# Differential-attention stage: exponent one step later, value products spread over the slot, probability tiles double-buffered by query pair

A Trainium2 kernel in raw Bass, reviewed for correctness before it was run.

## The reference

~~~python
import math
import jax, jax.numpy as jnp
from jax import lax
import numpy as np
D_MODEL = 1024
BATCH = 1
SEQ = 1024
DEPTH = 1
N_META = 16
BLOCK_Q = 128
HEAD_DIM = 64
N_HEADS_DIFF = 8
DIFF_V_DIM = 2 * HEAD_DIM
D_QK_DIFF = 2 * N_HEADS_DIFF * HEAD_DIM
D_DIFF = N_HEADS_DIFF * DIFF_V_DIM
N_HEADS_SB = 16
D_SB = N_HEADS_SB * HEAD_DIM
D_FF = 4 * D_MODEL
ROPE_THETA = 10000.0
EPS = 1e-6
IN_SIZES = [D_QK_DIFF, D_QK_DIFF, D_DIFF, D_SB, D_SB, D_SB, D_MODEL, D_MODEL]
D_IN = sum(IN_SIZES)
kernel_name = "hybrid_diffattn_stickbreaking_gated"
def lambda_init_fn(layer_idx):
    return 0.8 - 0.6 * math.exp(-0.3 * layer_idx)
def rmsnorm(x, g):
    xf = x.astype(jnp.float32)
    y = xf * lax.rsqrt(jnp.mean(xf * xf, axis=-1, keepdims=True) + EPS)
    return (y * g.astype(jnp.float32)).astype(x.dtype)
def rope(x, pos):
    d = x.shape[-1]
    inv = ROPE_THETA ** (-jnp.arange(0, d, 2, dtype=jnp.float32) / d)
    ang = pos.astype(jnp.float32)[:, None] * inv[None, :]
    cos, sin = jnp.cos(ang), jnp.sin(ang)
    xf = x.astype(jnp.float32)
    x1, x2 = xf[..., : d // 2], xf[..., d // 2:]
    out = jnp.concatenate([x1 * cos - x2 * sin, x2 * cos + x1 * sin], axis=-1)
    return out.astype(x.dtype)
def block_bounds():
    bounds = [(0, N_META)]
    for s in range(0, SEQ, BLOCK_Q):
        bounds.append((N_META + s, N_META + min(SEQ, s + BLOCK_Q)))
    return bounds
def diff_attn_block(qa, ka, va, lam, start, end):
    B = qa.shape[0]
    tq = end - start
    s = jnp.einsum('bhqd,bhkd->bhqk', qa[:, :, start:end], ka[:, :, :end]).astype(jnp.float32)
    s = s / math.sqrt(HEAD_DIM)
    causal = jnp.arange(start, end)[:, None] >= jnp.arange(end)[None, :]
    p = jax.nn.softmax(jnp.where(causal, s, -jnp.inf), axis=-1)
    p = p.reshape(B, N_HEADS_DIFF, 2, tq, end)
    a = p[:, :, 0] - lam * p[:, :, 1]
    return jnp.einsum('bhqk,bhkd->bhqd', a.astype(va.dtype), va[:, :, :end])
def stick_breaking_block(qb, kb, vb, start, end):
    z = jnp.einsum('bhqd,bhkd->bhqk', qb[:, :, start:end], kb[:, :, :end]).astype(jnp.float32)
    z = z / math.sqrt(HEAD_DIM)
    strict = jnp.arange(end)[None, :] < jnp.arange(start, end)[:, None]
    log_1m = jnp.where(strict, jax.nn.log_sigmoid(-z), 0.0)
    rcum = lax.cumsum(log_1m, axis=3, reverse=True)
    excl = jnp.concatenate([rcum[..., 1:], jnp.zeros_like(rcum[..., :1])], axis=-1)
    log_a = jax.nn.log_sigmoid(z) + excl
    a = jnp.where(strict, jnp.exp(log_a), 0.0)
    return jnp.einsum('bhqk,bhkd->bhqd', a.astype(vb.dtype), vb[:, :, :end])
def setup_inputs(seed: int = 0) -> dict:
    key = jax.random.key(seed)
    ks = jax.random.split(key, 16)
    nrm = jax.random.normal
    f32 = jnp.float32
    return {
        "x": nrm(ks[0], (BATCH, SEQ, D_MODEL), f32),
        "meta_tokens": nrm(ks[1], (N_META, D_MODEL), f32),
        "norm_mix_g": 1.0 + 0.02 * nrm(ks[2], (DEPTH, D_MODEL), f32),
        "w_in": nrm(ks[3], (DEPTH, D_MODEL, D_IN), f32) * D_MODEL ** -0.5,
        "lambda_q1": 0.1 * nrm(ks[4], (DEPTH, HEAD_DIM), f32),
        "lambda_k1": 0.1 * nrm(ks[5], (DEPTH, HEAD_DIM), f32),
        "lambda_q2": 0.1 * nrm(ks[6], (DEPTH, HEAD_DIM), f32),
        "lambda_k2": 0.1 * nrm(ks[7], (DEPTH, HEAD_DIM), f32),
        "subln_g": 1.0 + 0.02 * nrm(ks[8], (DEPTH, DIFF_V_DIM), f32),
        "w_out_a": nrm(ks[9], (DEPTH, D_DIFF, D_MODEL), f32) * D_DIFF ** -0.5,
        "w_out_b": nrm(ks[10], (DEPTH, D_SB, D_MODEL), f32) * D_SB ** -0.5,
        "w_out": nrm(ks[11], (DEPTH, D_MODEL, D_MODEL), f32) * D_MODEL ** -0.5,
        "norm_mlp_g": 1.0 + 0.02 * nrm(ks[12], (DEPTH, D_MODEL), f32),
        "w_up": nrm(ks[13], (DEPTH, D_MODEL, D_FF), f32) * D_MODEL ** -0.5,
        "w_down": nrm(ks[14], (DEPTH, D_FF, D_MODEL), f32) * D_FF ** -0.5,
        "norm_final_g": 1.0 + 0.02 * nrm(ks[15], (D_MODEL,), f32),
    }
def reference(x, meta_tokens, norm_mix_g, w_in, lambda_q1, lambda_k1, lambda_q2, lambda_k2,
              subln_g, w_out_a, w_out_b, w_out, norm_mlp_g, w_up, w_down, norm_final_g):
    B = x.shape[0]
    meta = jnp.broadcast_to(meta_tokens.astype(x.dtype)[None], (B, N_META, D_MODEL))
    h = jnp.concatenate([meta, x], axis=1)
    L = h.shape[1]
    pos = jnp.arange(L, dtype=jnp.int32)
    split_idx = list(np.cumsum(IN_SIZES)[:-1])
    bounds = block_bounds()
    for layer in range(DEPTH):
        lam_init = lambda_init_fn(layer)
        hn = rmsnorm(h, norm_mix_g[layer])
        proj = hn @ w_in[layer]
        qa, ka, va, qb, kb, vb, ga, gb = jnp.split(proj, split_idx, axis=-1)
        qa = rope(qa.reshape(B, L, 2 * N_HEADS_DIFF, HEAD_DIM).transpose(0, 2, 1, 3), pos)
        ka = rope(ka.reshape(B, L, 2 * N_HEADS_DIFF, HEAD_DIM).transpose(0, 2, 1, 3), pos)
        va = va.reshape(B, L, N_HEADS_DIFF, DIFF_V_DIM).transpose(0, 2, 1, 3)
        qb = qb.reshape(B, L, N_HEADS_SB, HEAD_DIM).transpose(0, 2, 1, 3)
        kb = kb.reshape(B, L, N_HEADS_SB, HEAD_DIM).transpose(0, 2, 1, 3)
        vb = vb.reshape(B, L, N_HEADS_SB, HEAD_DIM).transpose(0, 2, 1, 3)
        lam = (jnp.exp(jnp.sum(lambda_q1[layer].astype(jnp.float32) * lambda_k1[layer].astype(jnp.float32)))
               - jnp.exp(jnp.sum(lambda_q2[layer].astype(jnp.float32) * lambda_k2[layer].astype(jnp.float32)))
               + lam_init)
        outs_a, outs_b = [], []
        for (s0, e0) in bounds:
            outs_a.append(diff_attn_block(qa, ka, va, lam, s0, e0))
            outs_b.append(stick_breaking_block(qb, kb, vb, s0, e0))
        oa = jnp.concatenate(outs_a, axis=2)
        ob = jnp.concatenate(outs_b, axis=2)
        oa = rmsnorm(oa, subln_g[layer]) * (1.0 - lam_init)
        oa = oa.transpose(0, 2, 1, 3).reshape(B, L, D_DIFF)
        ob = ob.transpose(0, 2, 1, 3).reshape(B, L, D_SB)
        ua = oa @ w_out_a[layer]
        ub = ob @ w_out_b[layer]
        merged = jax.nn.sigmoid(ga) * ua + jax.nn.sigmoid(gb) * ub
        h = h + merged @ w_out[layer]
        hm = rmsnorm(h, norm_mlp_g[layer])
        h = h + jnp.square(jax.nn.relu(hm @ w_up[layer])) @ w_down[layer]
    h = rmsnorm(h, norm_final_g)
    return h[:, N_META:]
_drawn_inputs = setup_inputs
def setup_inputs(seed=0):
    import zlib
    import numpy as np
    out = dict(_drawn_inputs(seed))
    spreads = {}
    factors = {'norm_mix_g': 3.14,
     'lambda_k1': 4.285,
     'lambda_q2': 4.548,
     'subln_g': 18.262,
     'norm_mlp_g': 10.147,
     'norm_final_g': 22.929}
    for name, (base, spread) in spreads.items():
        noise = np.random.default_rng([zlib.crc32(name.encode()), seed]).standard_normal(out[name].shape)
        drawn = base * np.exp(spread * noise) if base else spread * noise
        out[name] = __import__('jax').numpy.asarray(drawn.astype(out[name].dtype))
    for name, factor in factors.items():
        out[name] = (out[name] * factor).astype(out[name].dtype)
    return out
~~~

## The kernel before

This version passed the check below.

Parts that the change does not touch are left out, as marked.

~~~python
from contextlib import ExitStack
import math
import numpy as np
import concourse.bass as bass
from concourse import mybir
F32 = mybir.dt.float32
F32R = mybir.dt.float32r
ALU = mybir.AluOpType
ACT = mybir.ActivationFunctionType
AXX = mybir.AxisListType.X
P = 128
BANK = 512
D = 1024
KT = D // P
META = 16
SEQ = 1024
L = META + SEQ
HD = 64
UNITS = 8
D_FF = 4 * D
EPS = 1e-6
LAM_INIT = 0.8 - 0.6 * math.exp(-0.3 * 0)
SCALE = 1.0 / math.sqrt(HD)
NEG = -1.0e30
ROPE_THETA = 10000.0
QA_COL, KA_COL, VA_COL = 0, D, 2 * D
QB_COL, KB_COL, VB_COL = 3 * D, 4 * D, 5 * D
GA_COL, GB_COL = 6 * D, 7 * D
Q_CHUNKS = [(META, 512), (META + 512, 512)]
K_CHUNKS = [(0, 352), (352, 344), (696, 344)]
QT = SEQ // P
KEY_TILES = QT + 1
def words(ap):
    return ap.bitcast(F32)
class Scratch:
# ... lines 36 to 44 left out
    def sb(self, name, shape, dt=F32):
        return self.ctx.enter_context(self.nc.sbuf_tensor(name, shape, dt))
    def sem(self, name):
        self.used.append(self.nc.alloc_semaphore(name))
# ... lines 49 to 51 left out
def stage_norm(nc, ps, x, meta, norm_g, ident, hn_hi, hn_lo):
    with Scratch(nc) as s:
# ... lines 54 to 70 left out
        with nc.Block() as block:
# ... lines 72 to 115 left out
            def _(pe):
                for n, (kt, c0, w, tiles) in enumerate(groups):
                    if n >= 8:
                        pe.wait_ge(lo_done, n - 7)
                    pe.wait_ge(scaled, order.index(tiles[-1]) + 1)
                    for i, t in enumerate(tiles):
                        m = META if t == QT else P
                        mm = pe.transpose(ps[n % 8][:, i * P:i * P + m], xt[0:m, t, kt * P:(kt + 1) * P],
                                          ident[0:m, 0:m])
                    mm.then_inc(turned, 1)
def product3(pe, bank, w_hi, w_lo, x_hi, x_lo, kts, first=True, last=True):
    for n, kt in enumerate(kts):
# ... lines 128 to 131 left out
def stage_channels(nc, ps, tag, w_in, cols, chunk_lists, hn_hi, hn_lo, rope, store, gate=None):
    chunks = [(w, t0, n) for w in range(2) for (t0, n) in chunk_lists[w]]
    C = len(chunks)
    first_of = [0, len(chunk_lists[0])]
    wv = w_in.rearrange("(k p) n -> p k n", p=P)
    with Scratch(nc) as s:
# ... lines 138 to 156 left out
        with nc.Block() as block:
# ... lines 158 to 190 left out
            def _(act):
                def split(u, w):
                    act.wait_ge(w_loaded[w], u * 16 + 16)
                    act.wait_ge(mm_done, u * C + (first_of[w] + len(chunk_lists[w])))
                    act.activation(w_hi[w][:, :, :], w_raw[w][:, :, :], ACT.Copy).then_inc(w_hi_done[w], 1)
                def swap(u, c):
# ... lines 197 to 291 left out
            def _(pe):
                bank_free = cos_done if rope else (hi_done if gate else lo_done)
                def body(u, first):
                    for c, (w, t0, n) in enumerate(chunks):
# ... lines 296 to 299 left out
                        mm = product3(pe, ps[c][:, 0:n],
                                      lambda k: w_hi[w][:, k, :], lambda k: w_lo[w][:, k, :],
                                      lambda k: hn_hi[:, k, t0:t0 + n], lambda k: hn_lo[:, k, t0:t0 + n], range(KT))
                        mm.then_inc(mm_done, 1)
                body(0, True)
                with pe.Fori(1, UNITS) as u:
                    body(u, False)
def stage_values(nc, ps, w_in, hn_hi, hn_lo, v_dram):
    T = QT + 1
    GROUPS = 2
    UPG = BANK // P
    with Scratch(nc) as s:
# ... lines 312 to 322 left out
        with nc.Block() as block:
# ... lines 324 to 377 left out
            def _(pe):
                def body(n, first):
                    for t in range(T):
# ... lines 381 to 383 left out
                        elif t == 0 and not first:
                            pe.wait_ge(lo_done, n * T)
                        elif not first:
                            pe.wait_ge(lo_done, n * T - T + t + 1)
                        for k in range(KT):
# ... lines 389 to 392 left out
                            pe.matmul(ps[t % 8][0:m, :], hn_lo[:, k, t0:t0 + m], w_hi[:, k, :],
                                      start=False, stop=False)
                            mm = pe.matmul(ps[t % 8][0:m, :], hn_hi[:, k, t0:t0 + m], w_hi[:, k, :],
                                           start=False, stop=(k == KT - 1))
                        mm.then_inc(mm_done, 1)
                body(0, True)
                with pe.Fori(1, 2 * GROUPS) as n:
                    body(n, False)
def score_chunks(i):
    w = META + P * (i + 1)
    return {1: [(0, w)], 2: [(0, w // 2), (w // 2, w - w // 2)], 3: K_CHUNKS}[-(-w // BANK)]
def turn_groups(i):
    tiles = list(range(i + 2))
    return [tiles[n:n + 4] for n in range(0, len(tiles), 4)]
CHUNKS_BEFORE = [sum(len(score_chunks(j)) for j in range(i)) for i in range(QT + 1)]
GROUPS_BEFORE = [sum(len(turn_groups(j)) for j in range(i)) for i in range(QT + 1)]
CPU = 2 * CHUNKS_BEFORE[QT]
GPH = GROUPS_BEFORE[QT]
def key_col(tile):
    return 0 if tile == 0 else META + P * (tile - 1)
def chunk_no(i, h, c):
    return 2 * CHUNKS_BEFORE[i] + h * len(score_chunks(i)) + c
def interleave(a, b):
    out, used = [], 0
    for n, x in enumerate(a):
        out.append(x)
        upto = (n + 1) * len(b) // len(a)
        out += b[used:upto]
        used = upto
    return out
def slot_order(chunks, groups):
    half = len(chunks) // 2
    g = len(groups) // 2
    return (interleave([("chunk", c) for c in chunks[:half]], [("group", x) for x in groups[:g]]),
            interleave([("chunk", c) for c in chunks[half:]], [("group", x) for x in groups[g:]]))
class UnitBuffers:
    def __init__(self, s, tag, v_parts):
        self.v_parts = v_parts
        self.LOADS = 2 + 8 + 2 * len(v_parts)
        self.q = [[s.sb(f"{tag}_q{p}{h}", [P, SEQ], F32R) for h in range(2)] for p in range(2)]
        self.k = [[[s.sb(f"{tag}_k{p}{h}{x}", [P, L], F32R) for x in range(2)] for h in range(2)] for p in range(2)]
        self.v = [s.sb(f"{tag}_v{p}", [P, KEY_TILES, 2 * P], F32R) for p in range(2)]
        self.loaded = s.sems(f"{tag}_loaded", 2)
    def zero_meta(self, dve, done):
        for p in range(2):
            dve.memset(self.v[p][:, 0, :].bitcast(F32), 0.0).then_inc(done, 1)
    def load(self, sp, u, p, q_dram, k_dram, v_dram, v_unit0):
        for h in range(2):
# ... lines 441 to 444 left out
        for a, b, n in self.v_parts:
            sp.dma_start(words(self.v[p][0:META, 0, b:b + n]),
                         v_dram[u + v_unit0, 0:META, a:a + n]).then_inc(self.loaded[p], 16)
            sp.dma_start(words(self.v[p][:, 1:KEY_TILES, b:b + n]),
                         v_dram[u + v_unit0, META:L, a:a + n].rearrange("(j p) c -> p j c", p=P)).then_inc(self.loaded[p], 16)
def stage_diff(nc, ps, q_dram, k_dram, v_dram, o_dram, lams, subln_g, ident, ident_r, mask_r):
    LAG, MIX_LAG, RING = 3, 2, 4
    S_BANKS, T_BANKS, PV_BANK, SUM_BANK = ps[0:4], ps[4:6], ps[6], ps[7]
    with Scratch(nc) as s:
        ub = UnitBuffers(s, "d", [(0, 0, HD), (3 * HD, HD, HD), (HD, P, P)])
        probs = s.sb("d_probs", [P, RING, 2, L])
        at_hi, at_lo = s.sb("d_at_hi", [P, KEY_TILES, 2 * P], F32R), s.sb("d_at_lo", [P, KEY_TILES, 2 * P], F32R)
        mx = s.sb("d_mx", [P, RING, 2, 4])
        neg_max = s.sb("d_neg_max", [P, RING, 2])
        row_sum = s.sb("d_row_sum", [P, RING, 2])
        weight = s.sb("d_weight", [P, RING, 2])
        coef = s.sb("d_coef", [P, RING])
        o_raw = s.sb("d_o_raw", [P, SEQ])
        o_sq = s.sb("d_o_sq", [P, BANK])
# ... lines 464 to 476 left out
        inverted, coef_done, scaled, mixed = s.sem("d_inverted"), s.sem("d_coef_done"), s.sem("d_scaled"), s.sem("d_mixed")
        turned, at_hi_done, at_lo_done = s.sem("d_turned"), s.sem("d_at_hi_done"), s.sem("d_at_lo_done")
        pv_done, o_copied, squared, summed = s.sem("d_pv_done"), s.sem("d_o_copied"), s.sem("d_squared"), s.sem("d_summed")
        normed = s.sem("d_normed")
        o_chain, o_hi_done, o_lo_done = s.sem("d_o_chain"), s.sem("d_o_hi_done"), s.sem("d_o_lo_done")
        o_stored = s.sems("d_o_stored", 2)
        def slot(i, j):
            chunks = [] if i is None else [(h, c) + kc for h in range(2) for c, kc in enumerate(score_chunks(i))]
            groups = [] if j is None else list(enumerate(turn_groups(j)))
            if not chunks:
                return [], [("group", g) for g in groups]
            return slot_order(chunks, groups)
        def run(eng, unit, flush):
            unit(0, 0, 0, True)
            unit(0, 1, 1, False)
            with eng.Fori(1, UNITS // 2) as v:
                unit(v, 0, v * 2, False)
                unit(v, 1, v * 2 + 1, False)
            flush(UNITS - 1)
        with nc.Block() as block:
            @block.sync
            def _(sp):
                for n, l in enumerate(lams):
                    sp.dma_start(lam_in[:, n, :], l).then_inc(small_loaded, 16)
                sp.dma_start(g8[:, :], subln_g.rearrange("o p -> p o"), allow_slow_non_contiguous=True).then_inc(small_loaded, 16)
# ... lines 502 to 504 left out
                def stores(u):
                    for half in range(2):
                        sp.wait_ge(o_lo_done, u * 2 + (half + 3))
                        for x, src in enumerate((o_hi, o_lo)):
                            sp.dma_start(o_dram[x, bass.ds(u * P, P), half * BANK:(half + 1) * BANK],
                                         words(src[:, half, :])).then_inc(o_stored[half], 16)
                with sp.Fori(0, UNITS // 2 - 1) as v:
                    for p in range(2):
                        sp.wait_ge(pv_done, (v * 2 + (p + 1)) * 4 + 1)
                        ub.load(sp, v * 2 + (p + 2), p, q_dram, k_dram, v_dram, 0)
                        stores(v * 2 + p)
                for p in range(2):
                    stores(UNITS - 2 + p)
                for half in range(2):
                    sp.wait_ge(o_stored[half], 32 * (UNITS + 1))
            @block.tensor
            def _(pe):
                def score(p, u, i, h, c, k0, n):
                    no = chunk_no(i, h, c)
                    bank = S_BANKS[no % 4]
                    pe.wait_ge(copied, u * CPU + (no + 1))
                    q = ub.q[p][h][:, i * P:(i + 1) * P]
                    last = c == len(score_chunks(i)) - 1
                    pe.matmul(bank[:, 0:n], q, ub.k[p][h][1][:, k0:k0 + n], start=True, stop=False)
                    mm = pe.matmul(bank[:, 0:n], q, ub.k[p][h][0][:, k0:k0 + n], start=False, stop=not last)
                    if last:
                        mm = pe.matmul(bank[:, n - P:n], ident_r[:, :], mask_r[:, :], start=False, stop=True)
                    mm.then_inc(scored, 1)
                def turn(u, i, n, tiles):
                    no = GROUPS_BEFORE[i] + n
                    if n == 0:
                        pe.wait_ge(mixed, u * QT + (i + 1))
                    pe.wait_ge(at_lo_done, u * GPH + (no + 1))
                    for x, t in enumerate(tiles):
                        mm = pe.transpose(T_BANKS[no % 2][:, x * P:(x + 1) * P],
                                          probs[:, i % RING, 0, key_col(t):key_col(t) + P], ident[:, :])
                    mm.then_inc(turned, 1)
                def values(p, u, sp_):
                    pe.wait_ge(at_lo_done, u * GPH + (2 + GROUPS_BEFORE[2 * sp_ + 2]))
                    pe.wait_ge(o_copied, u * 4 + (sp_ + 1))
                    n_t = 2 * sp_ + 3
                    for t in range(n_t):
                        q0 = P if t == n_t - 1 else 0
                        v_hi, v_lo = ub.v[p][:, t, 0:P], ub.v[p][:, t, P:2 * P]
                        o = PV_BANK[:, q0:2 * P]
                        pe.matmul(o, v_lo, at_hi[:, t, q0:2 * P], start=(t == 0), stop=False)
                        pe.matmul(o, v_hi, at_lo[:, t, q0:2 * P], start=False, stop=False)
                        mm = pe.matmul(o, v_hi, at_hi[:, t, q0:2 * P], start=False, stop=(t == n_t - 1))
                    mm.then_inc(pv_done, 1)
                def sums(u, half):
                    pe.wait_ge(squared, u * 2 + (half + 1))
                    pe.wait_ge(o_lo_done, u * 2 + (half + 2))
                    pe.matmul(SUM_BANK[:, :], ones[:, :], o_sq[:, :], start=True, stop=True).then_inc(summed, 1)
                def step(p, u, i, lp, lu, j):
                    halves = slot(i, j)
                    if not halves[0] and j is not None and j % 2 == 0 and j > 0:
                        values(lp, lu, j // 2 - 1)
                    for half, items in enumerate(halves):
                        for n, (kind, x) in enumerate(items):
                            if kind == "chunk":
                                score(p, u, i, *x)
                            else:
                                turn(lu, j, *x)
                            if half == 0 and n == 0 and j is not None and j % 2 == 0 and j > 0:
                                values(lp, lu, j // 2 - 1)
                    if j == QT - 1:
                        values(lp, lu, 3)
                    if j == 5:
                        sums(lu, 0)
                def unit(v, p, u, first):
                    pe.wait_ge(ub.loaded[p], (v + 1) * (16 * ub.LOADS))
                    for i in range(QT):
                        if i >= LAG:
                            step(p, u, i, p, u, i - LAG)
                        elif first:
                            step(p, u, i, p, u, None)
                        else:
                            step(p, u, i, 1 - p, u - 1, QT - LAG + i)
                        if i == LAG and not first:
                            sums(u - 1, 1)
                def flush(u):
                    for j in range(QT - LAG, QT):
                        step(0, 0, None, u % 2, u, j)
                    sums(u, 1)
                pe.wait_ge(prep, 5)
                run(pe, unit, flush)
            @block.vector
            def _(dve):
                def copy_scores(u, i, h, c, k0, n):
                    r, no = i % RING, chunk_no(i, h, c)
                    dve.wait_ge(scored, u * CPU + (no + 1))
                    if c:
# ... lines 597 to 600 left out
                def shift(u, i, h):
                    r, c = i % RING, len(score_chunks(i)) - 1
                    dve.wait_ge(copied, u * CPU + (chunk_no(i, h, c) + 5))
                    dve.tensor_scalar(neg_max[:, r, h:h + 1], mx[:, r, h, c:c + 1], -SCALE, None,
                                      ALU.mult).then_inc(shifted, 1)
                def invert(u, i, h):
                    r = i % RING
                    dve.wait_ge(exped, (u * QT + i) * 2 + (h + 1))
                    dve.reciprocal(weight[:, r, h:h + 1], row_sum[:, r, h:h + 1]).then_inc(inverted, 1)
# ... lines 610 to 613 left out
                def mix(u, i):
                    r, w = i % RING, META + P * (i + 1)
                    dve.wait_ge(coef_done, u * QT + (i + 1))
                    dve.wait_ge(scaled, u * QT + (i + 1))
                    dve.scalar_tensor_tensor(out=probs[:, r, 0, 0:w], in0=probs[:, r, 1, 0:w],
                                             scalar=coef[:, r:r + 1], in1=probs[:, r, 0, 0:w],
                                             op0=ALU.mult, op1=ALU.add).then_inc(mixed, 1)
                def low(u, i, n, tiles):
                    no = GROUPS_BEFORE[i] + n
                    m, q0 = len(tiles), (i % 2) * P
                    dve.wait_ge(at_hi_done, u * GPH + (no + 1))
                    dve.tensor_tensor(at_lo[:, tiles[0]:tiles[0] + m, q0:q0 + P],
                                      T_BANKS[no % 2][:, 0:m * P].rearrange("p (t c) -> p t c", c=P),
                                      at_hi[:, tiles[0]:tiles[0] + m, q0:q0 + P],
                                      ALU.subtract).then_inc(at_lo_done, 1)
                def square(u, half):
                    dve.wait_ge(o_copied, u * 4 + (2 * half + 3))
                    dve.tensor_tensor(o_sq[:, :], o_raw[:, half * BANK:(half + 1) * BANK],
                                      o_raw[:, half * BANK:(half + 1) * BANK], ALU.mult).then_inc(squared, 1)
                def normalise(u, half):
# ... lines 634 to 638 left out
                    dve.wait_ge(o_stored[half], u * 32 + 32)
                    dve.tensor_tensor(o_lo[:, half, :], o_norm[:, :], o_hi[:, half, :], ALU.subtract).then_inc(o_lo_done, 1)
                def step(u, i, mu, m, lu, j):
                    for half, items in enumerate(slot(i, j)):
                        if m is not None:
                            invert(mu, m, half)
                        for kind, x in items:
                            if kind == "chunk":
                                copy_scores(u, i, *x)
                            else:
                                low(lu, j, *x)
                        if i is not None:
                            shift(u, i, half)
                    if m is not None:
                        mix(mu, m)
                    if j == 4:
                        square(lu, 0)
                    if j == 5:
                        normalise(lu, 0)
                def unit(v, p, u, first):
                    for i in range(QT):
                        m = (u, i - MIX_LAG) if i >= MIX_LAG else (u, None) if first else (u - 1, QT - MIX_LAG + i)
                        j = (u, i - LAG) if i >= LAG else (u, None) if first else (u - 1, QT - LAG + i)
                        step(u, i, *m, *j)
                        if i == LAG and not first:
                            square(u - 1, 1)
                        if i == LAG + 1 and not first:
                            normalise(u - 1, 1)
                def flush(u):
                    for j in range(QT - LAG, QT):
                        m = j + LAG - MIX_LAG
                        step(u, None, u, m if m < QT else None, u, j)
                    square(u, 1)
                    normalise(u, 1)
                ub.zero_meta(dve, prep)
                dve.memset(ones[:, :], 1.0).then_inc(prep, 1)
                dve.memset(eps[:, :], EPS).then_inc(prep, 1)
                dve.wait_ge(small_loaded, 16 * 5)
# ... lines 677 to 686 left out
                dve.wait_ge(lam_spread, 1)
                dve.sem_inc(copied, 4)
                dve.sem_inc(at_lo_done, 2)
                dve.sem_inc(o_lo_done, 2)
                run(dve, unit, flush)
            @block.scalar
            def _(act):
                def exp(u, i, h):
                    r, w = i % RING, META + P * (i + 1)
                    act.wait_ge(shifted, (u * QT + i) * 2 + (h + 1))
                    act.activation(probs[:, r, h, 0:w], probs[:, r, h, 0:w], ACT.Exp, bias=neg_max[:, r, h:h + 1],
                                   scale=SCALE, accum_out=row_sum[:, r, h:h + 1]).then_inc(exped, 1)
                def high(u, i, n, tiles):
                    no = GROUPS_BEFORE[i] + n
                    m, q0 = len(tiles), (i % 2) * P
                    if n == 0 and i % 2 == 0:
                        act.wait_ge(pv_done, u * 4 + (i // 2 + 1))
                    act.wait_ge(turned, u * GPH + (no + 1))
                    act.activation(at_hi[:, tiles[0]:tiles[0] + m, q0:q0 + P],
                                   T_BANKS[no % 2][:, 0:m * P].rearrange("p (t c) -> p t c", c=P),
                                   ACT.Copy).then_inc(at_hi_done, 1)
                def copy_out(u, q):
                    act.wait_ge(pv_done, u * 4 + (q + 2))
                    act.wait_ge(o_lo_done, u * 2 + (q // 2 + 1))
                    act.activation(o_raw[:, q * 2 * P:(q + 1) * 2 * P], PV_BANK[:, 0:2 * P], ACT.Copy).then_inc(o_copied, 1)
                def out_rstd(u, half):
                    act.wait_ge(summed, u * 2 + (half + 1))
                    act.wait_ge(normed, u * 2 + (half + 1))
                    act.activation(o_rstd[:, :], SUM_BANK[:, :], ACT.Ln, bias=eps[:, 0:1], scale=1.0 / P).then_inc(o_chain, 1)
                    act.wait_ge(o_chain, (u * 2 + half) * 2 + 1)
                    act.activation(o_rstd[:, :], o_rstd[:, :], ACT.Exp, scale=-0.5).then_inc(o_chain, 1)
                def out_high(u, half):
                    act.wait_ge(normed, u * 2 + (half + 2))
                    act.wait_ge(o_stored[half], u * 32 + 32)
                    act.activation(o_hi[:, half, :], o_norm[:, :], ACT.Copy).then_inc(o_hi_done, 1)
                def step(u, i, lu, j):
                    if j is not None and j % 2 == 0 and j > 0:
                        copy_out(lu, j // 2 - 1)
                    for half, items in enumerate(slot(i, j)):
                        for kind, x in items:
                            if kind == "group":
                                high(lu, j, *x)
                        if i is not None:
                            exp(u, i, half)
                    if j == 5:
                        out_rstd(lu, 0)
                        out_high(lu, 0)
                    if j == QT - 1:
                        copy_out(lu, 3)
                def unit(v, p, u, first):
                    for i in range(QT):
                        step(u, i, *((u, i - LAG) if i >= LAG else (u, None) if first else (u - 1, QT - LAG + i)))
                        if i == LAG + 1 and not first:
                            out_rstd(u - 1, 1)
                            out_high(u - 1, 1)
                def flush(u):
                    for j in range(QT - LAG, QT):
                        step(u, None, u, j)
                    out_rstd(u, 1)
                    out_high(u, 1)
                act.sem_inc(pv_done, 1)
                act.sem_inc(o_copied, 1)
                act.sem_inc(normed, 1)
                act.wait_ge(lam_ready, 4)
                act.wait_ge(prep, 5)
                act.activation(lam_s[:, 2:4], lam_s[:, 0:2], ACT.Exp).then_inc(prep_exp, 1)
                for half in range(2):
                    act.sem_inc(o_stored[half], 32)
                run(act, unit, flush)
            @block.gpsimd
            def _(pool):
                pool.wait_ge(lam_ready, 6)
                pool.partition_broadcast(neg_lam[:, :], lam_s[0:1, 5:6]).then_inc(lam_spread, 1)
                with pool.Fori(0, UNITS) as u:
                    for i in range(QT):
                        r, w = i % RING, META + P * (i + 1)
                        pool.wait_ge(inverted, (u * QT + i) * 2 + 1)
                        pool.tensor_tensor(probs[:, r, 0, 0:w], probs[:, r, 0, 0:w], weight[:, r, 0:1].broadcast_to([P, w]),
                                           ALU.mult).then_inc(scaled, 1)
def stage_stick(nc, ps, q_dram, k_dram, v_dram, o_dram, ident, ident_r, mask_r):
    ITEMS = 2 * QT
    LAG, RING = 3, 4
    S_BANKS, T_BANKS, PV_BANKS = ps[0:4], ps[4:6], ps[6:8]
    GPU = 2 * GPH
    with Scratch(nc) as s:
        ub = UnitBuffers(s, "s", [(0, 0, 2 * P)])
        take = s.sb("s_take", [P, RING, L])
        leave = s.sb("s_leave", [P, RING, L])
        one = s.sb("s_one", [P, L])
        at_hi = s.sb("s_at_hi", [P, 2, KEY_TILES, 2 * P], F32R)
        at_lo = s.sb("s_at_lo", [P, 2, KEY_TILES, 2 * P], F32R)
        o_low = s.sb("s_o_low", [P, 2 * P])
        o_sum = s.sb("s_o_sum", [P, 2 * P])
# ... lines 780 to 782 left out
        scanned, taken = s.sem("s_scanned"), s.sem("s_taken")
        turned, at_hi_done, at_lo_done = s.sem("s_turned"), s.sem("s_at_hi_done"), s.sem("s_at_lo_done")
        pv_done, o_low_done, o_summed = s.sem("s_pv_done"), s.sem("s_o_low_done"), s.sem("s_o_summed")
        o_hi_done, o_lo_done = s.sem("s_o_hi_done"), s.sem("s_o_lo_done")
        o_stored = s.sems("s_o_stored", 4)
        def group_no(n, g):
            i, h = n // 2, n % 2
            return 2 * GROUPS_BEFORE[i] + h * len(turn_groups(i)) + g
        def slot(n, j):
            chunks = [] if n is None else [("chunk", (c,) + kc) for c, kc in enumerate(score_chunks(n // 2))]
            groups = [] if j is None else [("group", x) for x in enumerate(turn_groups(j // 2))]
# ... lines 794 to 801 left out
        with nc.Block() as block:
            @block.sync
            def _(sp):
# ... lines 805 to 813 left out
                with sp.Fori(0, UNITS // 2 - 1) as v:
                    for p in range(2):
                        sp.wait_ge(pv_done, (v * 2 + (p + 1)) * 8 + 2)
                        ub.load(sp, v * 2 + (p + 2), p, q_dram, k_dram, v_dram, UNITS)
                        stores(v * 2 + p)
# ... lines 819 to 823 left out
            def _(pe):
                def score(p, u, n_item, c, k0, n):
                    i, h = n_item // 2, n_item % 2
                    no = chunk_no(i, h, c)
# ... lines 828 to 833 left out
                    if last:
                        mm = pe.matmul(bank[:, n - P:n], ident_r[:, :], mask_r[:, :], start=False, stop=True)
                    mm.then_inc(scored, 1)
                def turn(u, n_item, g, tiles):
                    if g == 0:
                        pe.wait_ge(taken, u * ITEMS + (n_item + 1))
                    no = group_no(n_item, g)
                    pe.wait_ge(at_lo_done, u * GPU + (no + 1))
                    for x, t in enumerate(tiles):
                        mm = pe.transpose(T_BANKS[no % 2][:, x * P:(x + 1) * P],
                                          take[:, n_item % RING, key_col(t):key_col(t) + P], ident[:, :])
                    mm.then_inc(turned, 1)
                def values(p, u, s_, h):
                    last_item = 4 * s_ + 2 + h
                    pe.wait_ge(at_lo_done, u * GPU + (2 + group_no(last_item, len(turn_groups(2 * s_ + 1)) - 1) + 1))
                    pe.wait_ge(o_summed, u * 4 + (s_ + 1))
                    n_t = 2 * s_ + 3
                    for t in range(n_t):
# ... lines 852 to 855 left out
                        mm = pe.matmul(o, w, at_hi[:, h, t, q0:2 * P], start=False, stop=(t == n_t - 1))
                    mm.then_inc(pv_done, 1)
                def step(p, u, n, lp, lu, j):
                    for kind, x in slot(n, j):
                        if kind == "chunk":
# ... lines 861 to 884 left out
            def _(act):
                def sigmoids(u, n_item, c, k0, n):
# ... lines 887 to 891 left out
                    act.activation(take[:, n_item % RING, k0:k0 + n], S_BANKS[no % 4][:, 0:n], ACT.Sigmoid,
                                   scale=SCALE).then_inc(split, 1)
                def high(u, n_item, g, tiles):
                    i, h = n_item // 2, n_item % 2
                    q0, no, m = (i % 2) * P, group_no(n_item, g), len(tiles)
                    if g == 0 and i % 2 == 0:
                        act.wait_ge(pv_done, (u * 4 + i // 2) * 2 + (h + 1))
                    act.wait_ge(turned, u * GPU + (no + 1))
                    act.activation(at_hi[:, h, tiles[0]:tiles[0] + m, q0:q0 + P],
                                   T_BANKS[no % 2][:, 0:m * P].rearrange("p (t c) -> p t c", c=P),
                                   ACT.Copy).then_inc(at_hi_done, 1)
                def out_low(u, s_):
                    act.wait_ge(pv_done, (u * 4 + s_) * 2 + 4)
                    act.wait_ge(o_summed, u * 4 + (s_ + 1))
                    act.activation(o_low[0:HD, :], PV_BANKS[0][HD:P, 0:2 * P], ACT.Copy)
                    act.activation(o_low[HD:P, :], PV_BANKS[1][0:HD, 0:2 * P], ACT.Copy).then_inc(o_low_done, 1)
                def out_high(u, s_):
                    act.wait_ge(o_summed, u * 4 + (s_ + 2))
                    act.wait_ge(o_stored[s_], u * 32 + 32)
                    act.activation(o_hi[:, s_, :], o_sum[:, :], ACT.Copy).then_inc(o_hi_done, 1)
                def step(u, n, lu, j):
                    for kind, x in slot(n, j):
                        if kind == "chunk":
# ... lines 915 to 939 left out
            def _(dve):
# ... lines 941 to 947 left out
                def low(u, n_item):
                    i, h = n_item // 2, n_item % 2
                    q0 = (i % 2) * P
                    for g, tiles in enumerate(turn_groups(i)):
                        no, m = group_no(n_item, g), len(tiles)
                        dve.wait_ge(at_hi_done, u * GPU + (no + 1))
                        dve.tensor_tensor(at_lo[:, h, tiles[0]:tiles[0] + m, q0:q0 + P],
                                          T_BANKS[no % 2][:, 0:m * P].rearrange("p (t c) -> p t c", c=P),
                                          at_hi[:, h, tiles[0]:tiles[0] + m, q0:q0 + P],
                                          ALU.subtract).then_inc(at_lo_done, 1)
                def out_sum(u, s_):
                    dve.wait_ge(o_low_done, u * 4 + (s_ + 1))
# ... lines 960 to 1005 left out
def stage_constants(nc, ident, ident_r, causal_r, strict_r):
    with Scratch(nc) as s:
        masks = s.sb("c_masks", [P, 2, P])
        zeroed, selected, done = s.sem("c_zeroed"), s.sem("c_selected"), s.sem("c_done")
        with nc.Block() as block:
# ... lines 1011 to 1022 left out
            def _(dve):
                dve.wait_ge(selected, 3)
                dve.tensor_copy(ident_r[:, :], ident[:, :]).then_inc(done, 1)
                dve.tensor_copy(causal_r[:, :], masks[:, 0, :]).then_inc(done, 1)
                dve.tensor_copy(strict_r[:, :], masks[:, 1, :]).then_inc(done, 1)
                dve.wait_ge(done, 3)
def stage_merge(nc, ps, w_out_a, w_out_b, oa_dram, ob_dram, gate_dram, m_dram):
    CH = 2
# ... lines 1031 to 1140 left out
def stage_residual(nc, ps, x, w_out, mlp_g, m_dram, ident, h2, hm_hi, hm_lo):
    with Scratch(nc) as s:
# ... lines 1143 to 1157 left out
        TP = QT // 2
        with nc.Block() as block:
# ... lines 1160 to 1249 left out
            def _(pe):
                def product(v, t, p, first):
                    pe.wait_ge(m_loaded[p], (v + 1) * 32)
                    for half in range(2):
# ... lines 1254 to 1257 left out
                        product3(pe, ps[half][:, :], lambda k: m[p][0][:, k, :], lambda k: m[p][1][:, k, :],
                                 lambda k: w_hi[:, k, half * BANK:(half + 1) * BANK],
                                 lambda k: w_lo[:, k, half * BANK:(half + 1) * BANK], range(KT)).then_inc(mm_done, 1)
                def turn(t, p, first=False):
                    pe.wait_ge(scaled, t + 1)
                    if not first:
                        pe.wait_ge(lo_done, t * KT)
                    for k in range(KT):
                        mm = pe.transpose(ps[4 + k // 4][:, (k % 4) * P:(k % 4 + 1) * P], y[:, p, k * P:(k + 1) * P],
                                          ident[:, :])
                        if k % 4 == 3:
                            mm.then_inc(turned, 1)
                product(0, 0, 0, True)
                product(0, 1, 1, False)
# ... lines 1272 to 1278 left out
def stage_mlp(nc, ps, w_up, w_down, h2, hm_hi, hm_lo):
    FT = 4
    GROUPS = D_FF // (FT * P)
    CH = 2
    with Scratch(nc) as s:
# ... lines 1284 to 1300 left out
        UC = FT * CH
        DC = QT * 2
        with nc.Block() as block:
# ... lines 1304 to 1395 left out
            def _(pe):
                def body(g, first):
# ... lines 1398 to 1406 left out
                    for n in range(DC):
# ... lines 1408 to 1411 left out
                        for k in range(FT):
# ... lines 1413 to 1418 left out
                            mm = pe.matmul(o, x(r_hi), d_hi[half][:, k, :], start=False, stop=(k == FT - 1))
                        mm.then_inc(down_done, 1)
                body(0, True)
                with pe.Fori(1, GROUPS) as g:
# ... lines 1423 to 1458 left out
def layer(nc, a, cos, sin, out):
    with ExitStack() as keep:
        def sb(name, shape, dt=F32):
            return keep.enter_context(nc.sbuf_tensor(name, shape, dt))
        ps = [keep.enter_context(nc.psum_tensor(f"bank{i}", [P, BANK], F32)) for i in range(8)]
        ident, ident_r = sb("ident", [P, P]), sb("ident_r", [P, P], F32R)
        causal_r, strict_r = sb("causal_r", [P, P], F32R), sb("strict_r", [P, P], F32R)
        q_dram = [nc.dram_tensor(f"q_scratch{b}", (UNITS, 2, 2, HD, SEQ), F32).ap() for b in range(2)]
        k_dram = [nc.dram_tensor(f"k_scratch{b}", (UNITS, 2, 2, HD, L), F32).ap() for b in range(2)]
        v_dram = nc.dram_tensor("v_scratch", (2 * UNITS, L, 2 * P), F32).ap()
        o_dram = [nc.dram_tensor(f"o_scratch{b}", (2, D, SEQ), F32).ap() for b in range(2)]
        m_dram = nc.dram_tensor("m_scratch", (2, D, SEQ), F32).ap()
        gate_dram = nc.dram_tensor("gate_scratch", (2, D, SEQ), F32).ap()
# ... lines 1472 to 1502 left out
INPUTS = ["x", "meta_tokens", "norm_mix_g", "w_in", "lambda_q1", "lambda_k1", "lambda_q2", "lambda_k2", "subln_g",
# ... lines 1504 to 1509 left out
def kernel(**inputs):
# ... lines 1511 to 1514 left out
    for name in INPUTS:
        arrays[f"in_{name}"] = np.ascontiguousarray(inputs[name])
        aps[name] = nc.dram_tensor(f"in_{name}", arrays[f"in_{name}"].shape, F32, kind="ExternalInput").ap()
    tables = []
    for name, table in zip(("rope_cos", "rope_sin"), rope_tables()):
        arrays[name] = table
        tables.append(nc.dram_tensor(name, table.shape, F32, kind="ExternalInput").ap())
    out = nc.dram_tensor("out_0", (1, SEQ, D), F32, kind="ExternalOutput").ap()
# ... lines 1523 to 1526 left out
~~~

## The change

The change deepens the software pipeline of `stage_diff`. The exponent of a query tile runs one step after its scores. The value product of a pair of query tiles is cut into key tiles and issued between score chunks and transposes, instead of as one block. `at_hi` and `at_lo` get a second buffer so that the next pair can be filled while the previous one is multiplied, and the copy-out, square, sum and normalise steps move later to match.

~~~diff
--- before.py
+++ after.py
@@ -424,8 +424,14 @@
     half = len(chunks) // 2
     g = len(groups) // 2
     return (interleave([("chunk", c) for c in chunks[:half]], [("group", x) for x in groups[:g]]),
             interleave([("chunk", c) for c in chunks[half:]], [("group", x) for x in groups[g:]]))
+def groups_later(items):
+    out = list(items)
+    for n in range(len(out) - 1, 0, -1):
+        if out[n][0] == "chunk" and out[n - 1][0] == "group":
+            out[n - 1], out[n] = out[n], out[n - 1]
+    return out
 class UnitBuffers:
     def __init__(self, s, tag, v_parts):
         self.v_parts = v_parts
         self.LOADS = 2 + 8 + 2 * len(v_parts)
@@ -447,14 +453,14 @@
                          v_dram[u + v_unit0, 0:META, a:a + n]).then_inc(self.loaded[p], 16)
             sp.dma_start(words(self.v[p][:, 1:KEY_TILES, b:b + n]),
                          v_dram[u + v_unit0, META:L, a:a + n].rearrange("(j p) c -> p j c", p=P)).then_inc(self.loaded[p], 16)
 def stage_diff(nc, ps, q_dram, k_dram, v_dram, o_dram, lams, subln_g, ident, ident_r, mask_r):
-    LAG, MIX_LAG, RING = 3, 2, 4
+    EXP_LAG, MIX_LAG, LAG, RING = 1, 2, 3, 4
     S_BANKS, T_BANKS, PV_BANK, SUM_BANK = ps[0:4], ps[4:6], ps[6], ps[7]
     with Scratch(nc) as s:
         ub = UnitBuffers(s, "d", [(0, 0, HD), (3 * HD, HD, HD), (HD, P, P)])
         probs = s.sb("d_probs", [P, RING, 2, L])
-        at_hi, at_lo = s.sb("d_at_hi", [P, KEY_TILES, 2 * P], F32R), s.sb("d_at_lo", [P, KEY_TILES, 2 * P], F32R)
+        at_hi, at_lo = s.sb("d_at_hi", [P, 2, KEY_TILES, 2 * P], F32R), s.sb("d_at_lo", [P, 2, KEY_TILES, 2 * P], F32R)
         mx = s.sb("d_mx", [P, RING, 2, 4])
         neg_max = s.sb("d_neg_max", [P, RING, 2])
         row_sum = s.sb("d_row_sum", [P, RING, 2])
         weight = s.sb("d_weight", [P, RING, 2])
@@ -485,8 +491,12 @@
             groups = [] if j is None else list(enumerate(turn_groups(j)))
             if not chunks:
                 return [], [("group", g) for g in groups]
             return slot_order(chunks, groups)
+        def back(u, i, lag, first):
+            return (u, i - lag) if i >= lag else (u, None) if first else (u - 1, QT + i - lag)
+        def late(j, lag):
+            return j + LAG - lag if j + LAG - lag < QT else None
         def run(eng, unit, flush):
             unit(0, 0, 0, True)
             unit(0, 1, 1, False)
             with eng.Fori(1, UNITS // 2) as v:
@@ -509,9 +519,9 @@
                             sp.dma_start(o_dram[x, bass.ds(u * P, P), half * BANK:(half + 1) * BANK],
                                          words(src[:, half, :])).then_inc(o_stored[half], 16)
                 with sp.Fori(0, UNITS // 2 - 1) as v:
                     for p in range(2):
-                        sp.wait_ge(pv_done, (v * 2 + (p + 1)) * 4 + 1)
+                        sp.wait_ge(pv_done, (v * 2 + (p + 1)) * 4 + 2)
                         ub.load(sp, v * 2 + (p + 2), p, q_dram, k_dram, v_dram, 0)
                         stores(v * 2 + p)
                 for p in range(2):
                     stores(UNITS - 2 + p)
@@ -538,54 +548,59 @@
                     for x, t in enumerate(tiles):
                         mm = pe.transpose(T_BANKS[no % 2][:, x * P:(x + 1) * P],
                                           probs[:, i % RING, 0, key_col(t):key_col(t) + P], ident[:, :])
                     mm.then_inc(turned, 1)
-                def values(p, u, sp_):
-                    pe.wait_ge(at_lo_done, u * GPH + (2 + GROUPS_BEFORE[2 * sp_ + 2]))
-                    pe.wait_ge(o_copied, u * 4 + (sp_ + 1))
-                    n_t = 2 * sp_ + 3
-                    for t in range(n_t):
+                def values(p, u, pair):
+                    n_t = 2 * pair + 3
+                    at = pair % 2
+                    def tile(t):
+                        if t == 0:
+                            pe.wait_ge(at_lo_done, u * GPH + (2 + GROUPS_BEFORE[2 * pair + 2]))
+                            pe.wait_ge(o_copied, u * 4 + (pair + 1))
                         q0 = P if t == n_t - 1 else 0
                         v_hi, v_lo = ub.v[p][:, t, 0:P], ub.v[p][:, t, P:2 * P]
                         o = PV_BANK[:, q0:2 * P]
-                        pe.matmul(o, v_lo, at_hi[:, t, q0:2 * P], start=(t == 0), stop=False)
-                        pe.matmul(o, v_hi, at_lo[:, t, q0:2 * P], start=False, stop=False)
-                        mm = pe.matmul(o, v_hi, at_hi[:, t, q0:2 * P], start=False, stop=(t == n_t - 1))
-                    mm.then_inc(pv_done, 1)
+                        pe.matmul(o, v_lo, at_hi[:, at, t, q0:2 * P], start=(t == 0), stop=False)
+                        pe.matmul(o, v_hi, at_lo[:, at, t, q0:2 * P], start=False, stop=False)
+                        mm = pe.matmul(o, v_hi, at_hi[:, at, t, q0:2 * P], start=False, stop=(t == n_t - 1))
+                        if t == n_t - 1:
+                            mm.then_inc(pv_done, 1)
+                    return tile, n_t
                 def sums(u, half):
                     pe.wait_ge(squared, u * 2 + (half + 1))
                     pe.wait_ge(o_lo_done, u * 2 + (half + 2))
                     pe.matmul(SUM_BANK[:, :], ones[:, :], o_sq[:, :], start=True, stop=True).then_inc(summed, 1)
-                def step(p, u, i, lp, lu, j):
-                    halves = slot(i, j)
-                    if not halves[0] and j is not None and j % 2 == 0 and j > 0:
-                        values(lp, lu, j // 2 - 1)
-                    for half, items in enumerate(halves):
-                        for n, (kind, x) in enumerate(items):
-                            if kind == "chunk":
-                                score(p, u, i, *x)
-                            else:
-                                turn(lu, j, *x)
-                            if half == 0 and n == 0 and j is not None and j % 2 == 0 and j > 0:
-                                values(lp, lu, j // 2 - 1)
-                    if j == QT - 1:
-                        values(lp, lu, 3)
-                    if j == 5:
+                def step(p, u, i, lp, lu, j, before=None):
+                    items = sum(slot(i, j), [])
+                    tile, n_t, done = None, 0, 0
+                    if j == 0 and before:
+                        tile, n_t = values(*before, 3)
+                    elif j is not None and j % 2 == 0 and j > 0:
+                        tile, n_t = values(lp, lu, j // 2 - 1)
+                    for n, (kind, x) in enumerate(items):
+                        if kind == "chunk":
+                            score(p, u, i, *x)
+                        else:
+                            turn(lu, j, *x)
+                        upto = (n + 1) * n_t // len(items)
+                        for t in range(done, upto):
+                            tile(t)
+                        done = upto
+                    if j == 6:
                         sums(lu, 0)
                 def unit(v, p, u, first):
                     pe.wait_ge(ub.loaded[p], (v + 1) * (16 * ub.LOADS))
                     for i in range(QT):
-                        if i >= LAG:
-                            step(p, u, i, p, u, i - LAG)
-                        elif first:
-                            step(p, u, i, p, u, None)
-                        else:
-                            step(p, u, i, 1 - p, u - 1, QT - LAG + i)
-                        if i == LAG and not first:
+                        lu, j = back(u, i, LAG, first)
+                        step(p, u, i, p if i >= LAG else 1 - p, lu, j, None if first else (1 - p, u - 1))
+                        if j == 2 and not first:
                             sums(u - 1, 1)
                 def flush(u):
                     for j in range(QT - LAG, QT):
                         step(0, 0, None, u % 2, u, j)
+                    tile, n_t = values(u % 2, u, 3)
+                    for t in range(n_t):
+                        tile(t)
                     sums(u, 1)
                 pe.wait_ge(prep, 5)
                 run(pe, unit, flush)
             @block.vector
@@ -619,13 +634,13 @@
                                              scalar=coef[:, r:r + 1], in1=probs[:, r, 0, 0:w],
                                              op0=ALU.mult, op1=ALU.add).then_inc(mixed, 1)
                 def low(u, i, n, tiles):
                     no = GROUPS_BEFORE[i] + n
-                    m, q0 = len(tiles), (i % 2) * P
+                    m, q0, at = len(tiles), (i % 2) * P, i // 2 % 2
                     dve.wait_ge(at_hi_done, u * GPH + (no + 1))
-                    dve.tensor_tensor(at_lo[:, tiles[0]:tiles[0] + m, q0:q0 + P],
+                    dve.tensor_tensor(at_lo[:, at, tiles[0]:tiles[0] + m, q0:q0 + P],
                                       T_BANKS[no % 2][:, 0:m * P].rearrange("p (t c) -> p t c", c=P),
-                                      at_hi[:, tiles[0]:tiles[0] + m, q0:q0 + P],
+                                      at_hi[:, at, tiles[0]:tiles[0] + m, q0:q0 + P],
                                       ALU.subtract).then_inc(at_lo_done, 1)
                 def square(u, half):
                     dve.wait_ge(o_copied, u * 4 + (2 * half + 3))
                     dve.tensor_tensor(o_sq[:, :], o_raw[:, half * BANK:(half + 1) * BANK],
@@ -641,34 +656,32 @@
                 def step(u, i, mu, m, lu, j):
                     for half, items in enumerate(slot(i, j)):
                         if m is not None:
                             invert(mu, m, half)
-                        for kind, x in items:
+                        for kind, x in groups_later(items):
                             if kind == "chunk":
                                 copy_scores(u, i, *x)
                             else:
                                 low(lu, j, *x)
                         if i is not None:
                             shift(u, i, half)
                     if m is not None:
                         mix(mu, m)
-                    if j == 4:
+                    if j == 6:
                         square(lu, 0)
-                    if j == 5:
+                    if j == 7:
                         normalise(lu, 0)
                 def unit(v, p, u, first):
                     for i in range(QT):
-                        m = (u, i - MIX_LAG) if i >= MIX_LAG else (u, None) if first else (u - 1, QT - MIX_LAG + i)
-                        j = (u, i - LAG) if i >= LAG else (u, None) if first else (u - 1, QT - LAG + i)
-                        step(u, i, *m, *j)
-                        if i == LAG and not first:
+                        lu, j = back(u, i, LAG, first)
+                        step(u, i, *back(u, i, MIX_LAG, first), lu, j)
+                        if j == 2 and not first:
                             square(u - 1, 1)
-                        if i == LAG + 1 and not first:
+                        if j == 3 and not first:
                             normalise(u - 1, 1)
                 def flush(u):
                     for j in range(QT - LAG, QT):
-                        m = j + LAG - MIX_LAG
-                        step(u, None, u, m if m < QT else None, u, j)
+                        step(u, None, u, late(j, MIX_LAG), u, j)
                     square(u, 1)
                     normalise(u, 1)
                 ub.zero_meta(dve, prep)
                 dve.memset(ones[:, :], 1.0).then_inc(prep, 1)
@@ -697,17 +710,17 @@
                     act.activation(probs[:, r, h, 0:w], probs[:, r, h, 0:w], ACT.Exp, bias=neg_max[:, r, h:h + 1],
                                    scale=SCALE, accum_out=row_sum[:, r, h:h + 1]).then_inc(exped, 1)
                 def high(u, i, n, tiles):
                     no = GROUPS_BEFORE[i] + n
-                    m, q0 = len(tiles), (i % 2) * P
+                    m, q0, at = len(tiles), (i % 2) * P, i // 2 % 2
                     if n == 0 and i % 2 == 0:
                         act.wait_ge(pv_done, u * 4 + (i // 2 + 1))
                     act.wait_ge(turned, u * GPH + (no + 1))
-                    act.activation(at_hi[:, tiles[0]:tiles[0] + m, q0:q0 + P],
+                    act.activation(at_hi[:, at, tiles[0]:tiles[0] + m, q0:q0 + P],
                                    T_BANKS[no % 2][:, 0:m * P].rearrange("p (t c) -> p t c", c=P),
                                    ACT.Copy).then_inc(at_hi_done, 1)
                 def copy_out(u, q):
-                    act.wait_ge(pv_done, u * 4 + (q + 2))
+                    act.wait_ge(pv_done, u * 4 + (q + 3))
                     act.wait_ge(o_lo_done, u * 2 + (q // 2 + 1))
                     act.activation(o_raw[:, q * 2 * P:(q + 1) * 2 * P], PV_BANK[:, 0:2 * P], ACT.Copy).then_inc(o_copied, 1)
                 def out_rstd(u, half):
                     act.wait_ge(summed, u * 2 + (half + 1))
@@ -718,34 +731,36 @@
                 def out_high(u, half):
                     act.wait_ge(normed, u * 2 + (half + 2))
                     act.wait_ge(o_stored[half], u * 32 + 32)
                     act.activation(o_hi[:, half, :], o_norm[:, :], ACT.Copy).then_inc(o_hi_done, 1)
-                def step(u, i, lu, j):
-                    if j is not None and j % 2 == 0 and j > 0:
-                        copy_out(lu, j // 2 - 1)
-                    for half, items in enumerate(slot(i, j)):
+                def step(eu, e, lu, j):
+                    for half, items in enumerate(slot(e, j)):
+                        if e is not None:
+                            exp(eu, e, half)
                         for kind, x in items:
                             if kind == "group":
                                 high(lu, j, *x)
-                        if i is not None:
-                            exp(u, i, half)
-                    if j == 5:
+                    if j is not None and j % 2 == 1 and j > 1:
+                        copy_out(lu, j // 2 - 1)
+                    if j == 7:
                         out_rstd(lu, 0)
                         out_high(lu, 0)
-                    if j == QT - 1:
-                        copy_out(lu, 3)
                 def unit(v, p, u, first):
                     for i in range(QT):
-                        step(u, i, *((u, i - LAG) if i >= LAG else (u, None) if first else (u - 1, QT - LAG + i)))
-                        if i == LAG + 1 and not first:
+                        lu, j = back(u, i, LAG, first)
+                        step(*back(u, i, EXP_LAG, first), lu, j)
+                        if j == 1 and not first:
+                            copy_out(u - 1, 3)
+                        if j == 3 and not first:
                             out_rstd(u - 1, 1)
                             out_high(u - 1, 1)
                 def flush(u):
                     for j in range(QT - LAG, QT):
-                        step(u, None, u, j)
+                        step(u, late(j, EXP_LAG), u, j)
+                    copy_out(u, 3)
                     out_rstd(u, 1)
                     out_high(u, 1)
-                act.sem_inc(pv_done, 1)
+                act.sem_inc(pv_done, 2)
                 act.sem_inc(o_copied, 1)
                 act.sem_inc(normed, 1)
                 act.wait_ge(lam_ready, 4)
                 act.wait_ge(prep, 5)
~~~

## The check

The check is the build for the chip, then a run in the instruction-level simulator with its race detector on. The run must end, and the outputs must be finite and agree with the reference within bounds. The ways it can end:

A. it passes
B. a data race: two accesses to the same memory (SBUF, PSUM or DRAM) that nothing orders, a PSUM bank conflict among them
C. a semaphore race: a wait that different increments can meet, or an increment or clear that is not ordered with a wait and can change what the wait sees
D. deadlock or hang: instructions wait on each other for ever, whether the build finds the cycle, the simulator stops, or the run times out
E. NaN or inf turns up in an output or on the way
F. wrong values: finite, but they differ from the reference by more than the check allows
G. a read of memory that was never written or still holds another tile's data, or an access out of bounds
H. the build refuses the kernel: no space, an operand or instruction that the hardware rules do not allow, or a check of the builder such as low-precision accumulation
I. the chip stops the program with an error

## The review, before the run

Constants used: `GROUPS_BEFORE` and `CHUNKS_BEFORE` are both [0,1,2,3,5,7,9,11,14], so GPH=14 and CPU=28. Let g = 4u+pair be the global pair number.

**at_hi / at_lo, now two buffers (least trusted).** The buffer is `i // 2 % 2` in `high` and `low`, and `pair % 2` in `values`. Four pairs per unit keep the parity across units. Pair g must wait for pair g-2. `high` waits `pv_done >= u * 4 + (i // 2 + 1)` and ACT now seeds 2, so g-1 pairs are finished, which is 0..g-2. This is exact. `low` is behind `at_hi_done`, so it inherits the wait. While pair p is multiplied at j=2p+2, item j writes the other buffer. At j=0, pair 3 reads buffer 1 and item 0 writes buffer 0. Every tile read was written by its own pair, and the last tile reads only `P:2*P`.

**pv_done, other waits.** `copy_out` waits g+3, so g+1 pairs are done. The load waits `(v * 2 + (p + 1)) * 4 + 2`, so all four pairs of that unit are done. This matters because pair 3 now reads `ub.v[1-p]` in step 3 of the next unit. PE cannot increment before ACT's `sem_inc`, because its first value product needs ACT's `high`.

**PV_BANK.** `tile(0)` waits `o_copied >= u * 4 + (pair + 1)` with a seed of 1, so pairs 0..g-1 are copied. Copy-outs run at j=3, 5, 7 and then j=1 of the next unit. Value products run at j=2, 4, 6 and then j=0. They alternate. The interleaved transposes and scores use other banks, so no start flag disturbs the open group.

**Tile distribution.** `upto = (n + 1) * n_t // len(items)` reaches n_t on the last item. The cases are 5 items/3 tiles, 8/5, 4/7, 5/9, and 2/7 in the flush. Pair 3 is issued explicitly after the flush.

**Ring of four in probs.** Item i is copied at step i, exponentiated at i+1, mixed at i+2 and turned at i+3. DVE's `low(i)` in step i+3 has seen `at_hi_done`, and so `turned`, before `copy_scores(i+4)`. `neg_max` and `row_sum` are protected because `invert(i)` waits `exped` before `shift(i+4)`.

**Order and deadlock.** In DVE step S, `invert(S-2)` needs ACT step S-1, whose exponent needs `shift(S-2)`. PE `turn` needs `mixed(S-3)` from DVE step S-1. `tile(0)` needs lows and copy-outs from step S-1 or earlier. `sums` at j=6 and j=2 waits for a square at the end of the same DVE step, and that step needs only PE work already issued. `out_rstd` at j=7 and j=3 follows those sums. No cycle is found.

**groups_later.** `interleave` always puts chunks first here: [c,c,g], [c,c,c,g], [c,g], [c,g,g]. The function therefore changes nothing within a half.

**o_raw, o_sq, SUM_BANK.** DVE order is square 0 (j=6), normalise 0 (j=7), square 1 (j=2), normalise 1 (j=3). `o_sq` is rewritten only after `summed` has been seen through `out_rstd`. `copy_out(u, 0)` at j=3 needs 2u-1 normalises, and (u-1, 0) is the last of them. `square` counts of 4u+2 and 4u+4 copies agree with the copy-outs.

**SP.** `stores(u)` waits for normalise (u,1) at step 6 of unit u+1. The load of unit u+2 is issued at step 3 of unit u+1, before that wait.

**First unit and flush.** `back` gives None where no earlier unit exists. `late(j, 1)` gives 7, None, None and `late(j, 2)` gives 6, 7, None, so every item is exponentiated and mixed once. ACT with `slot(e, j)` keeps the group order, because `slot` and `interleave` split the groups without reordering them.

**Space.** The second buffers add 18,432 bytes per partition. The stage comes to about 159 KB with constants, against about 208 KiB usable (the Trainium skill, SBUF page). The hidden part of `layer` could keep `hn` resident, but `stage_stick` plus `hn` would exceed the limit already. Projections for both branches most likely finish first.

**Numerics.** The arithmetic and accumulation order are unchanged.

Chances: A 90, B 3, C 1, D 2, E 0.5, F 1, G 0.5, H 1.5, I 0.5.
Forecast: A

## The result

The version passed the check.

## Which parts matter

Each of these was run through the same check:

- the change without its part at lines 709 to 747 (from `act.wait_ge(pv_done, u * 4 + (q + 2))`) of the kernel before: deadlocked ("DeadlockException: Deadlock detected! / simulate(): machine quiescent with 13 timeline(s) still parked — deadlock: /   core 0 I-13372: parked on SemWait { wait: SyncWait { sync_type: semaphore, id: 118, ant_name: Some("d_pv_done"), wait_mode: sem_ge_reg, wait_value: None, wait_reg: Some("SP_tmp_3358") }, receive_overhead_ns: 0 }")

## Why

**Positions on the engines.** The leave-out run shows that the PE and DVE moves need the ACT move. That run kept the old ACT tail: `copy_out`, `step`, `unit`, `flush` and the seed `act.sem_inc(pv_done, 1)`. It deadlocked, and the printed waiter is SP on `d_pv_done`.

Counting unit 0 of that variant gives the following code order.
- ACT ends item j=5 with `out_rstd(lu, 0)` and `out_high(lu, 0)`, and `high` for j=6 comes after them.
- PE issues `sums(lu, 0)` after all items of the j=6 step.
- DVE issues `square(lu, 0)` at the end of the j=6 step, after both `low` calls of j=6.

So ACT waits for `summed`, PE waits for `squared`, and DVE waits for `at_hi_done` from the `high` that ACT has not reached. SP's first loop wait is `(0 + 1) * 4 + 2`, which is 6. With a seed of 1 it needs five pairs, and PE stops before pair 4, so SP is a victim. Only SP's line is printed. The three-way cycle is a reading of the code.

The full change moves `out_rstd(lu, 0)` to `if j == 7:`. It then stands after `high` of j=6, and the circle is gone. The second half has the same shape: `square` and `sums` at j=2, `out_rstd` at j=3, all one unit later; for the last unit they are issued by hand in `flush`.

**Seed and waits on `pv_done`.** Let g = 4u + pair. With `act.sem_inc(pv_done, 2)`:
- `high` waits g+1, so pairs 0 to g-2 are finished. That is exactly the earlier user of buffer `i // 2 % 2`.
- `copy_out` waits `u * 4 + (q + 3)`, so pair g itself is finished.
- SP waits `(v * 2 + (p + 1)) * 4 + 2`, so all four pairs of the unit are finished.

If `copy_out` had kept `q + 2` with a seed of 2, it could read `PV_BANK` before the pair was complete. If SP had kept `+ 1` with a seed of 2, its wait could be met with pair 3 of the unit unfinished, and `ub.load` could overwrite `ub.v[p]` while that pair, which runs in the next unit, still reads it. Neither slip was run.

**Two buffers.** Four pairs per unit keep the parity of `pair % 2` across units. Pair 3 reads buffer 1 at j=0 while item 0 fills buffer 0. With one buffer and the seed of 2, `high` for pair g could write over data that pair g-1 still reads (not run).

**`PV_BANK`.** `tile(0)` waits `o_copied` at g+1 with a seed of 1, so the g earlier pairs are copied. Scores, transposes and sums use `ps[0:4]`, `ps[4:6]` and `ps[7]`. A `start` there lies in another bank and leaves the spread-out group alone; the Trainium skill's PSUM page limits the clearing to the output's own bank.

**Tile counts.** `upto = (n + 1) * n_t // len(items)` equals `n_t` at the last item, so the `stop` matmul and its increment are always issued. The flush issues pair 3 by hand.

**Not settled.** The other parts of the change were not left out one at a time. `groups_later` changes no order: in each pairing that occurs, a half's groups already follow its chunks. No timing is shown, so any gain in speed is open.

## On a chip

Nothing shown says whether the new schedule is faster, or how it runs on a chip. The Trainium skill's PSUM page says two engines in one bank and quadrant at once raise an error there; in the code, `pv_done` and `o_copied` keep PE and ACT apart on `PV_BANK`, and the simulator's pass is the only test of that.

## The review in hindsight

The forecast of A was right. The deciding step was the paragraph on order: "`sums` at j=6 and j=2 waits for a square at the end of the same DVE step", followed by "`out_rstd` at j=7 and j=3 follows those sums". The leave-out run touches this point, for with the old ACT tail (positions, `copy_out` wait and seed together) the kernel stops.

One link there was thin. The review says the DVE step "needs only PE work already issued". The same DVE step also needs `at_hi_done`, which comes from ACT's `high` of j=6. The conclusion holds because `high` of j=6 stands before `out_rstd` of j=7 in ACT's code, but the review did not write that down. By the reading above, it is the link that breaks in the leave-out run.

The counts on `pv_done`, with a seed of 2 against waits of g+1, g+3 and the load's `+ 2`, were worked out in numbers. The "least trusted" mark went to `at_hi` / `at_lo`. The one run with a part left out says nothing separate about those buffers.

## What to carry to other kernels

When a stage of a software pipeline moves to a later step, list its position on every engine, and check that no engine waits for the result before issuing the work the result depends on. The leave-out run, in which ACT alone kept its old positions and seed, deadlocked; in the cycle read from the code it is the positions that matter. Read the waiter in a deadlock message as one of many, since the run reported 13 parked timelines and the printed one need not lie on the cycle.
